# A change to a kernel

A Trainium2 kernel in raw Bass. Each change is traced through the code before it is run; then its result is given, and at the end why.

## The inputs

From the reference program:

~~~python
D_MODEL = 1024
BATCH = 1
SEQ = 256
DEPTH = 2
N_HEADS = 8
N_KV_HEADS = 2
HEAD_DIM = 64
GQA_GROUP = N_HEADS // N_KV_HEADS
ATTN_WIDTH = N_HEADS * HEAD_DIM
KV_WIDTH = N_KV_HEADS * HEAD_DIM
WINDOW = 128
BLOCK = 128
ROPE_THETA = 500000.0
ROT_DIM = HEAD_DIM // 4
POOL_SIZES = (2, 4, 8, 16)
POOL_WIDTH = D_MODEL // 2
POOL_GROUP = POOL_WIDTH // len(POOL_SIZES)
N_BRANCHES = 2
IN_WIDTH = ATTN_WIDTH + 2 * KV_WIDTH + POOL_WIDTH + N_BRANCHES * D_MODEL
D_FF = 2816
EPS = 1e-6
SSD_D_INNER = D_MODEL
SSD_HEADDIM = 64
SSD_HEADS = SSD_D_INNER // SSD_HEADDIM
SSD_GROUPS = 2
SSD_HPG = SSD_HEADS // SSD_GROUPS
SSD_STATE = 128
SSD_CONV = 4
SSD_CHUNK = 128
SSD_CONV_DIM = SSD_D_INNER + 2 * SSD_GROUPS * SSD_STATE
RET_HEADS = 4
RET_QK_DIM = 128
RET_HEAD_V = D_MODEL // RET_HEADS
RET_CHUNK = 128
ROPE_BASE = 10000.0
ATT_Q_HEADS = 16
ATT_KV_HEADS = 2
ATT_GROUP = ATT_Q_HEADS // ATT_KV_HEADS
ATT_HEAD_DIM = D_MODEL // ATT_Q_HEADS
ATT_BLOCK = 128
REL_BUCKETS = 32
def setup_inputs(seed=0):
    out = dict(first_inputs(seed))
    for name, value in second_inputs(seed + 1).items():
        if name != "x":
            out[name + "_2"] = value
    return out
def setup_inputs(seed=0):
    import zlib
    import numpy as np
    out = dict(_drawn_inputs(seed))
    spreads = {}
    factors = {'b_gate': 5.766, 'attn_sink': 8.0, 'attn_sinks_2': 6.973}
    for name, (base, spread) in spreads.items():
        noise = np.random.default_rng([zlib.crc32(name.encode()), seed]).standard_normal(out[name].shape)
        drawn = base * np.exp(spread * noise) if base else spread * noise
        out[name] = __import__('jax').numpy.asarray(drawn.astype(out[name].dtype))
    for name, factor in factors.items():
        out[name] = (out[name] * factor).astype(out[name].dtype)
    return out
~~~

## The kernel

This version passes the check below. Parts that the changes do not touch are left out, as marked.

~~~python
from contextlib import ExitStack
import numpy as np
import concourse.bass as bass
from concourse import mybir
ALU = mybir.AluOpType
ACT = mybir.ActivationFunctionType
AX = mybir.AxisListType
F32 = mybir.dt.float32
F32R = mybir.dt.float32r
ds = bass.ds
P = 128
EPS = 1e-6
SLOTS = 4
RAWS = 5
UNIT = 2048
# ... lines 16 to 66 left out
    last = {}
# ... lines 68 to 72 left out
        last=last,
# ... lines 74 to 80 left out
def build(nc, a):
    depth, dm, d_ff = a["ffn1_w1"].shape
    kd = dm // P
# ... lines 84 to 101 left out
    with ExitStack() as ctx:
# ... lines 103 to 106 left out
        w_hi = sb("w_hi", [P, SLOTS, UNIT], F32R)
        raw = sb("raw", [P, RAWS, UNIT])
        w_lo = nc.alloc_sbuf_tensor_at("w_lo", [P, RAWS, UNIT], F32R, offset=nc.sbuf_base - RAWS * UNIT * 4)
        h = sb("h", [P, 2, dm])
        xt = sb("xt", [P, kd, 2, 2 * P], F32R)
        xt_hi, xt_lo = xt[:, :, 0, :], xt[:, :, 1, :]
        yt_hi = sb("yt_hi", [P, kd, 2 * P], F32R)
        yt_lo = sb("yt_lo", [P, kd, 2 * P], F32R)
        after = nc.alloc_sbuf_tensor_at("after", [P, 16, 2, P], F32, offset=nc.sbuf_base - 2 * kd * 2 * P * 4)
# ... lines 116 to 180 left out
        S = dict(rows=view(2048, 2, 1536), padded=view(5120, 12, 2 * P + 3), z=view(2048, 2, dm), cb=view(4096, 2, 3 * P),
                 conv=lambda t: view(11776 + 256 * t if t < 10 else 9216 + 256 * (t - 10), 2 * P),
                 skip=view(7168, 2, dm), xdt=view(5120, 2, dm), gate=view(9728, 2, dm), seg=view(11776, 6, 2 * P), scaled=view(13312, dm),
                 y=view(7168, 2, dm))
# ... lines 185 to 197 left out
        raw_loaded = [sem(f"raw_loaded{s}") for s in range(RAWS)]
        hi_split = [sem(f"hi_split{s}") for s in range(SLOTS)]
        unit_split = [sem(f"unit_split{s}") for s in range(SLOTS)]
        unit_used = [sem(f"unit_used{s}") for s in range(SLOTS)]
# ... lines 202 to 280 left out
        def unit_count(pos):
            return pos % SLOTS, pos // SLOTS + 1
        def width(pos):
            return short.get(pos, UNIT)
        def raw_count(pos):
            return pos % RAWS, pos // RAWS + 1
        def used_count(pos, r=1):
# ... lines 288 to 331 left out
        def _(sp):
            def load(pos, parts):
                at, _ = raw_count(pos)
                if pos >= RAWS:
                    slot, n = used_count(pos - RAWS)
# ... lines 337 to 542 left out
                                                        da[:, :, hd:hd + 1].broadcast_to([P, 2, P]), ALU.mult) \
                                    .then_inc(after_ready, 1)
                            pool.wait_ge(mean_ready, mean_count(1, l, "s"))
                            nc.gpsimd.tensor_tensor(rp[:, :], ms[:, 2:4], minus_half[:, 0:2], ALU.pow) \
                                .then_inc(rs_ready, 1)
                        if block:
                            for r in range(2):
                                mean_scale(block, l, "post_" + name, r)
                if not block:
                    for r in range(2):
                        mean_scale(0, depth - 1, "final", r)
        @block_.tensor
        def _(pe):
            for s in range(SLOTS):
                pe.sem_inc(unit_used[s], 2)
            def product(x_hi, x_lo, kt, r, pos, w0, cols, out, start, stop):
                k, w = slice(r * P, (r + 1) * P), slice(w0, w0 + cols)
                hi, lo = w_hi[:, pos % SLOTS, w], w_lo[:, pos % RAWS, w]
                for n, (x, y) in enumerate(((x_hi, hi), (x_hi, lo), (x_lo, hi))):
                    last = nc.tensor.matmul(out, x[:, kt, k], y, start=start and n == 0, stop=stop and n == 2)
                return last
            def transposes(bank, src, c):
                for t in range(2):
                    for r in range(2):
                        last = nc.tensor.transpose(work[bank][:, (2 * t + r) * P:(2 * t + r + 1) * P],
                                                   src[:, r, c + t * P:c + (t + 1) * P], ident[:, :])
                return last
            def turn(block, l, name, src, pairs, wait):
                for i in pairs:
                    bank, n = count("work", block, l, name, i)
                    wait(i)
                    pe.wait_ge(work_read[bank], n)
                    transposes(bank, src, 2 * i * P).then_inc(work_filled[bank], 1)
            def turned(block, l, name, i):
                bank, n = count("work", block, l, name, i)
                pe.wait_ge(work_read[bank], n + 1)
            def turn_h(stage, r):
                banks = turn_banks(stage, r)
                for pair in range(4):
                    if stage and pair % 2 == 0:
                        pe.wait_ge(h_ready, h_count(stage, r, pair // 2))
                    elif pair == 0:
                        pe.wait_ge(x_loaded[r], 16)
                        pe.wait_ge(ident_loaded, 16)
                    for t in range(2):
                        kt = 2 * pair + t
                        last = nc.tensor.transpose(banks[pair][:, t * P:(t + 1) * P], h[:, r, kt * P:(kt + 1) * P],
                                                   ident[:, :])
                    last.then_inc(h_turned, 1)
            def first_chunk(stage, pos, out, early=lambda: None):
                turn_at = 4 if not stage else 7 if stages[stage] == (1, 0, "f1") else 6
                for r in range(2):
                    for q in range(2):
                        slot, n = unit_count(pos + q)
                        if stage or r:
                            pe.wait_ge(unit_split[slot], n + 1)
                        for t in range(4):
                            kt = 4 * q + t
                            if not stage and r == 0 and t == 0:
                                pe.wait_ge(first_split, q + 1)
                            if not stage and r == 0 and t == 2:
                                pe.wait_ge(unit_split[slot], n + 1)
                            if r == 0 and kt == turn_at:
                                turn_h(stage, 1)
                            if kt % 2 == 0:
                                pe.wait_ge(xt_ready, turn_count(stage, r, kt // 2))
                            last = product(xt_hi, xt_lo, kt, r, pos + q, t * 512, 512, out(r), kt == 0, kt == kd - 1)
                        last.then_inc(unit_used[slot], 1)
            def ffn(block, name, l):
                stage = number[block, l, name]
                u = first_unit[block, l, name]
                hidden_before = ffn_count(block, l, name, 4)
                steps_before = ffn_count(block, l, name, steps + 1)
                def gate_up_turned(pos, step, q):
                    slot, n = unit_count(pos + q)
                    pe.wait_ge(unit_split[slot], n + 1)
                    for s in range(2):
                        if q == 0 and step > 1:
                            pe.wait_ge((gate_added, up_added)[s], turned_count(block, l, name, step - 1))
                        elif q == 0 and s:
# ... lines 623 to 637 stand in the diff
                    pe.wait_ge(unit_split[slot], n + 1)
                    if q == 0:
                        pe.wait_ge(up_added, turned_count(block, l, name, steps - 2))
                    for t in range(4):
                        kt = 4 * q + t
                        last = product(xt_hi, xt_lo, kt, r, pos + q, t * 512, 512, work[2 + r],
                                       kt == 0, kt == kd - 1)
                    last.then_inc(unit_used[slot], 1)
                def turn_hidden():
                    pe.wait_ge(hidden_ready, hidden_before + 2)
                    for t in range(2):
                        for r in range(2):
                            last = nc.tensor.transpose(acc[3][:, (2 * t + r) * P:(2 * t + r + 1) * P],
                                                       hid[:, r, t * P:(t + 1) * P], ident[:, :])
                    last.then_inc(hidden_turned, 1)
                def turn_scale():
                    pe.wait_ge(rs_ready, norm_count(block, l, "pre_" + name, 1))
                    for r in range(2):
                        last = nc.tensor.transpose(acc[2][:, r * P:(r + 1) * P], rs[:, r:r + 1].broadcast_to([P, P]),
                                                   ident[:, :])
                    last.then_inc(spread_turned, 1)
                def turn_hidden_row(j, r):
                    pe.wait_ge(hidden_ready, hidden_before + (2 + (r + 1)))
                    if r == 0:
                        pe.wait_ge(hidden_split, steps_before + j)
                    for t in range(2):
                        last = nc.tensor.transpose(work[r][:, t * P:(t + 1) * P], hid[:, r, t * P:(t + 1) * P],
                                                   ident[:, :])
                    last.then_inc(hidden_turned, 1)
                def down_part(pos, r, c, k0, first=False, end=False):
                    slot, n = unit_count(pos)
                    for t in range(2):
                        last = product(yt_hi, yt_lo, k0 + t, r, pos, t * dm + c * half, half,
                                       acc[2 * r + c][:, :], first and t == 0, end and t == 1)
                    return last
                def down(pos, step, r, k0=0, first=False, end=False):
                    slot, n = unit_count(pos)
                    pe.wait_ge(unit_split[slot], n + 1)
                    pe.wait_ge(hidden_split, steps_before + (step + 1 + (r if step == steps - 1 else 0)))
                    last = down_part(pos, r, 0, k0, first, end)
                    if end:
                        last.then_inc(half_summed, 1)
                    down_part(pos, r, 1, k0, first, end).then_inc(unit_used[slot], 1)
                if name == "f1" and l + block == 0:
                    pe.wait_ge(heat_set, 1)
                    for _ in range(48):
                        nc.tensor.matmul(acc[3][:, 0:P], heat[:, :], heat[:, :], start=True, stop=True)
                    turn_h(stage, 0)
                first_chunk(stage, u, lambda r: work[2 + r][:, :])
                for j in range(steps - 2):
                    gate_up_turned(u + 2 + 3 * j, j + 1, 0)
                    if j == 0:
                        turn_hidden()
                        turn_scale()
                    if j == 0 and stage == 0:
                        pe.wait_ge(consts_loaded, 80)
                        nc.tensor.matmul(acc[1][0:16, 0:3 * P], field[0:32, 4096:4112], field[0:32, 4200:4584],
                                         start=True, stop=True).then_inc(table_ready, 1)
                    gate_up_turned(u + 2 + 3 * j, j + 1, 1)
                    if j == 0:
                        pe.wait_ge(spread_ready, ffn_index(block, l, name) + 1)
                    if j == 0 and stage == 0:
                        pe.wait_ge(table_ready, 2)
                    for r in range(2):
                        down(u + 4 + 3 * j, j, r, hidden_slot(j), j == 0)
                j = steps - 2
                for r in range(2):
                    for q in range(2):
                        gate_up_rows(u + 2 + 3 * j, q, r)
                turn_hidden_row(steps - 1, 0)
                down(u + 4 + 3 * j, j, 0)
                turn_hidden_row(steps - 1, 1)
                down(u + 3 * steps - 1, steps - 1, 0, 2, end=True)
                down(u + 4 + 3 * j, j, 1)
                slot, n = unit_count(u + 3 * steps - 1)
                pe.wait_ge(hidden_split, steps_before + (steps + 1))
                at = 3 if stage + 1 == len(stages) else 2 if stages[stage + 1][0] > block else block or name == "f2"
                if at == 0:
                    turn_h(stage + 1, 0)
                down_part(u + 3 * steps - 1, 1, 0, 2, end=True).then_inc(half_summed, 1)
# ... lines 718 to 722 left out
            def part(block, l, name, i, q, pos, r, x, kts=4, cols=512, units=2, turn_name=None):
# ... lines 724 to 728 left out
                for t in range(kts):
                    kt = kts * q + t
                    if turn_name and r == 0 and kt % 2 == 0:
                        turned(block, l, turn_name, kt // 2)
                    last = product(x[0], x[1], kt, r, pos, t * cols, cols, acc[2 * pair + r][:, 0:cols],
                                   kt == 0, q == units - 1 and t == kts - 1)
# ... lines 735 to 739 left out
            def project_out(block, l, pos):
                def rows(c, q, r, turn_name=None):
# ... lines 742 to 747 left out
                    for t in range(4):
                        kt = 4 * q + t
                        if turn_name and kt % 2 == 0:
                            turned(block, l, turn_name, kt // 2)
                        last = product(yt_hi, yt_lo, kt, r, u, t * 512, 512, acc[2 * r + c][:, :], kt == 0, kt == kd - 1)
# ... lines 753 to 767 left out
            def scores(block, l, g, r, q, k):
                cols = P * key_tiles(block, r)
                for i in range(0, 4, 2):
                    banks = [fill(block, l, f"scores{g}{r}", i + s) for s in range(2)]
                    for j in range(2):
                        for s in range(2):
                            half_rows = slice(64 * s, 64 * s + 64)
# ... lines 775 to 781 left out
            def probs_turned(block, l, g, r, e):
                nk = key_tiles(block, r)
                for hp in range(4):
                    bank, filled = fill(block, l, f"probsT{g}{r}", hp)
                    pe.wait_ge(probs_scaled, events(block, l, [8 * n for n in PASSES], 8 * g + 4 * r + hp + 1))
                    for s in range(2):
                        for kt in range(nk):
                            last = nc.tensor.transpose(bank[:, (s * nk + kt) * P:(s * nk + kt + 1) * P],
                                                       e(g, r, hp)[:, s, kt * P:(kt + 1) * P], ident[:, :])
                    last.then_inc(filled, 1)
            def values(block, l, g, r, e, v, kv):
# ... lines 793 to 795 left out
                for i in range(0, 4, 2):
                    for s in range(2):
                        turned(block, l, f"probsT{g}{r}", i + s)
                    for j in range(2):
                        for kt in range(nk):
                            for s in range(2):
                                pT = e(g, r, i + s).rearrange("p s n -> p (s n)")
                                last = nc.tensor.matmul(
                                    acc[2 * pair + i // 2][64 * s:64 * s + 64, j * 256 + r * P:j * 256 + (r + 1) * P],
                                    v[:, kt, kv(i) * 64:kv(i) * 64 + 64], pT[:, (j * nk + kt) * P:(j * nk + kt + 1) * P],
                                    start=kt == 0, stop=kt == nk - 1)
# ... lines 807 to 810 left out
            def mixer1(l):
                m = first_unit[0, l, "m"]
                xt, yt = (xt_hi, xt_lo), (yt_hi, yt_lo)
                upper = (yt_hi[:, 4:8, :], yt_lo[:, 4:8, :])
                pair, _ = count("chunks", 0, l, "q")
                def rows(name, i, q, r):
                    part(0, l, name, i, q, m + {"gate": 5 + 2 * i, "gate_b": 11, "br_p": 13 + i, "br_a": 15 + i}[name] + q, r,
                         upper if name == "br_a" else yt if name == "br_p" else xt, units=1 if name[:2] == "br" else 2)
# ... lines 819 to 822 left out
                project(0, l, "kv", 0, (m + 2,), xt, 8, 256)
                project(0, l, "p", 0, (m + 3, m + 4), xt)
# ... lines 825 to 877 left out
            def mixer2(l):
                m = first_unit[1, l, "m"]
                xt, yt = (xt_hi, xt_lo), (yt_hi, yt_lo)
                def chunk(name, c, first, x=xt, turn_name=None, **kw):
# ... lines 882 to 887 left out
                def half(name, c, q, first, r, x=xt, turn_name=None):
                    part(1, l, name, c, q, m + first + q, r, x, turn_name=turn_name)
                def both(name, c, q, first, x=xt, turn_name=None):
# ... lines 891 to 931 left out
                for i in range(4):
                    r, hp = divmod(i, 2)
                    bank, filled = fill(1, l, "ret", i)
                    for s in range(2):
                        hd = 2 * hp + s
                        turned(1, l, "decay", hd)
                        v = slice(hd * 256, hd * 256 + 256)
# ... lines 939 to 1025 left out
                def weigh(hd):
# ... lines 1027 to 1030 left out
                    c, v = (hd % 8) * 64, slice(hd * 64, hd * 64 + 64)
# ... lines 1032 to 1068 left out
        def _(act):
            def split(pos):
# ... lines 1071 to 1077 left out
                nc.scalar.copy(w_hi[:, slot, 0:n], raw[:, at, 0:n]).then_inc(hi_split[slot], 1)
            def split_half(pos, i):
                c = slice(i * UNIT // 2, (i + 1) * UNIT // 2)
# ... lines 1081 to 1084 left out
                nc.scalar.copy(w_hi[:, pos, c], raw[:, pos, c]).then_inc(hi_split[pos] if i else first_hi, 1)
# ... lines 1086 to 1120 left out
            def turn_hi_rows(stage, r, pairs):
                g = gain(stages[stage][2])
                banks = turn_banks(stage, r)
                for pair in pairs:
                    act.wait_ge(h_turned, turn_count(stage, r, pair))
                    for t in range(2):
                        kt = 2 * pair + t
                        last = nc.scalar.activation(xt_hi[:, kt, r * P:(r + 1) * P],
                                                    banks[pair][:, t * P:(t + 1) * P], ACT.Copy, scale=vec[:, g + kt:g + kt + 1])
# ... lines 1130 to 1293 left out
            def mixer1(l):
# ... lines 1295 to 1302 left out
                take(0, l, "q", 0, m + 1, [(slice(0, 512), lambda r: A["qk"][:, r, 0:512])])
                through(5)
                take(0, l, "kv", 0, m + 2, [(slice(0, P), lambda r: A["qk"][:, r, 512:640]),
                                            (slice(P, 2 * P), lambda r: A["v"][:, r, :])])
                through(6)
                take(0, l, "p", 0, m + 4, [(slice(0, 512), lambda r: A["p"][:, r, :])])
# ... lines 1309 to 1338 left out
            def mixer2(l):
# ... lines 1340 to 1347 left out
                def rows(name, c, last, dst, func=ACT.Copy):
                    take(1, l, name, c, m + last, [(slice(0, 512), lambda r: dst[:, r, c * 512:(c + 1) * 512])], func)
# ... lines 1350 to 1355 left out
                take(1, l, "akv", 0, m + 5, [(slice(0, P), lambda r: B["k"][:, r, :]),
                                             (slice(P, 2 * P), lambda r: B["v"][:, r, :]),
                                             (slice(2 * P, KV), lambda r: dt_x[:, r, :])])
# ... lines 1359 to 1388 left out
                turn_hi(1, l, "turn_r", range(4), yt_hi, 0, [gain("ret") + t for t in range(kd)])
# ... lines 1390 to 1476 left out
                turn_hi(1, l, "turn_s", range(4), yt_hi, 0, [gain("s") + t for t in range(kd)])
# ... lines 1478 to 1492 left out
        def _(dve):
            nc.vector.memset(heat[:, :], 0.0).then_inc(heat_set, 1)
            for s in range(SLOTS):
# ... lines 1496 to 1500 left out
            def split(pos):
# ... lines 1502 to 1507 left out
                nc.vector.tensor_tensor(w_lo[:, at, 0:n], raw[:, at, 0:n], w_hi[:, slot, 0:n].bitcast(F32),
                                        ALU.subtract).then_inc(unit_split[slot], 1)
            def split_half(pos, i):
                c = slice(i * UNIT // 2, (i + 1) * UNIT // 2)
                dve.wait_ge(hi_split[pos] if i else first_hi, 1 if i else pos + 1)
                nc.vector.tensor_tensor(w_lo[:, pos, c], raw[:, pos, c], w_hi[:, pos, c].bitcast(F32),
                                        ALU.subtract).then_inc(unit_split[pos] if i else first_split, 1)
            def turn_lo(block, l, name, pairs, hi, lo, k0, scale):
                for i in pairs:
                    bank, _ = count("work", block, l, name, i)
                    dve.wait_ge(hi_turned, count("split", block, l, name, i)[1])
                    for t in range(2):
                        k = 2 * i + t
                        s = vec[:, scale[k]:scale[k] + 1] if isinstance(scale, list) else scale
                        last = nc.vector.scalar_tensor_tensor(
                            lo[:, k0 + k, :], work[bank][:, t * 256:(t + 1) * 256], s,
                            hi[:, k0 + k, :].bitcast(F32), ALU.mult, ALU.subtract)
                    last.then_inc(work_read[bank], 1)
            def turn_lo_rows(stage, r, pairs):
                g = gain(stages[stage][2])
                banks = turn_banks(stage, r)
                for pair in pairs:
                    dve.wait_ge(xt_hi_ready, turn_count(stage, r, pair))
                    for t in range(2):
                        kt, k = 2 * pair + t, slice(r * P, (r + 1) * P)
                        last = nc.vector.scalar_tensor_tensor(
                            xt_lo[:, kt, k], banks[pair][:, t * P:(t + 1) * P], vec[:, g + kt:g + kt + 1],
                            xt_hi[:, kt, k].bitcast(F32), ALU.mult, ALU.subtract)
# ... lines 1536 to 1624 left out
            def ffn(block, name, l):
# ... lines 1626 to 1650 left out
                def hidden_row(r):
                    dve.wait_ge(hidden_hi, steps_before + (steps + r))
                    k = slice(r * P, (r + 1) * P)
# ... lines 1654 to 1709 left out
            def mask_scores(block, l, g, r, e, by_head, sink):
                cols = P * key_tiles(block, r)
                for hp in range(4):
# ... lines 1713 to 1715 left out
                    nc.vector.scalar_tensor_tensor(
                        piece, work[bank][:, :].rearrange("p (s n) -> p s n", s=2)[:, :, 0:cols], 64 ** -0.5,
                        by_head(r, slice(4 * (hp // 2) + hp % 2, 4 * (hp // 2) + hp % 2 + 3, 2)), ALU.mult, ALU.add).then_inc(work_read[bank], 1)
# ... lines 1719 to 1805 left out
            def mixer2(l):
# ... lines 1807 to 1898 left out
                turn_lo(1, l, "turn_r", range(4), yt_hi, yt_lo, 0, [gain("ret") + t for t in range(kd)])
# ... lines 1900 to 2005 left out
                def carry(g):
                    bank, n = count("work", 1, l, "mid", g)
                    dve.wait_ge(work_filled[bank], n)
                    c = slice(g * 512, (g + 1) * 512)
# ... lines 2010 to 2019 left out
                def skipped(g):
                    pair, _ = count("chunks", 1, l, "ys", g)
                    c = slice(g * 512, (g + 1) * 512)
# ... lines 2023 to 2027 left out
                def outputs(g):
                    c = slice(g * 512, (g + 1) * 512)
# ... lines 2030 to 2064 left out
                turn_lo(1, l, "turn_s", range(4), yt_hi, yt_lo, 0, [gain("s") + t for t in range(kd)])
# ... lines 2066 to 2097 left out
def constants():
# ... lines 2099 to 2104 left out
        return np.ascontiguousarray(both.reshape(2, P, 2, n).transpose(1, 0, 2, 3), dtype=f)
    band = np.where(np.abs(rows[:, None] - rows[None, :]) <= 128, 0.0, -1e30)
    window = np.zeros((4, 2 * P, 2 * P))
    for g, w in enumerate((2, 4, 8, 16)):
        for t in rows:
            lo, hi = max(t - w // 2, 0), min(t + w // 2, 2 * P)
            window[g, lo:hi, t] = 1.0 / (hi - lo)
# ... lines 2112 to 2161 left out
~~~

## The check

Each version is built for the chip and then run in the instruction-level simulator with its race detector on. The run must end, and the outputs must be finite and agree with the reference within bounds. A version can fail by a data race, a semaphore race, a deadlock, NaN or inf, wrong values, a read of memory that it has not written, or a refusal by the build. The simulator fills memory that was never written with NaN and refuses most reads of bytes that still belong to an earlier tile.

## Change 1, to the kernel above

~~~diff
--- before.py
+++ after.py
@@ -623,15 +623,16 @@
                             pe.wait_ge(hidden_ready, hidden_before + 2)
                         for i in range(2):
                             out = work[2 * s + i]
-                            for t in range(4):
-                                kt, w = 4 * q + t, slice(t * 512 + s * 256 + i * P, t * 512 + s * 256 + (i + 1) * P)
-                                hi, lo = w_hi[:, (pos + q) % SLOTS, w], w_lo[:, (pos + q) % RAWS, w]
-                                if kt:
-                                    nc.tensor.matmul(out[:, 0:2 * P], lo, xt[:, kt, 0, :], start=False, stop=False)
-                                last = nc.tensor.matmul(out, hi, xt[:, kt, :, :].rearrange("p a n -> p (a n)"),
-                                                        start=kt == 0, stop=kt == kd - 1)
-                                if not kt:
-                                    nc.tensor.matmul(out[:, 0:2 * P], lo, xt[:, kt, 0, :], start=False, stop=False)
+                            for low in ((False, True) if q == 0 else (True, False)):
+                                for t in range(4):
+                                    kt, w = 4 * q + t, slice(t * 512 + s * 256 + i * P, t * 512 + s * 256 + (i + 1) * P)
+                                    if low:
+                                        nc.tensor.matmul(out[:, 0:2 * P], w_lo[:, (pos + q) % RAWS, w], xt[:, kt, 0, :],
+                                                         start=False, stop=False)
+                                    else:
+                                        last = nc.tensor.matmul(out, w_hi[:, (pos + q) % SLOTS, w],
+                                                                xt[:, kt, :, :].rearrange("p a n -> p (a n)"),
+                                                                start=kt == 0, stop=kt == kd - 1)
                         last.then_inc(unit_used[slot], 1)
                 def gate_up_rows(pos, q, r):
                     slot, n = unit_count(pos + q)
~~~

### Trace

1. The diff has one hunk, in `gate_up_turned` on the PE queue.
   - The single `t` loop becomes a `low` loop around a `t` loop. For `q == 0` the order is four hi matmuls, then four lo matmuls. For `q == 1` it is four lo, then four hi.
   - `last` is assigned only in the hi branch.
   - `last.then_inc(unit_used[slot], 1)` is unchanged text.
   - Touched: `work[2*s+i]` (four PSUM banks), `w_hi[(pos+q)%4]`, `w_lo[(pos+q)%5]`, `xt`, and `unit_used[slot]`. No shape, slice or semaphore changes.

2. Operands. The stationary operand is `w_lo[:, .., w]` or `w_hi[:, .., w]`, 128 columns wide. For t=3, s=1, i=1 the slice is 1920 to 2048, inside UNIT = 2048. The lo matmul moves `xt[:, kt, 0, :]`, 256 columns, into `out[:, 0:256]`. The hi matmul moves 512 columns into `out`, 512 fp32 = 2048 bytes, one bank. All are F32R from SBUF into PSUM. These match the removed lines, so no new operand form appears.

3. Are the PSUM accumulation bits still right?
   - For q=0 the first matmul on each bank is hi with kt=0, `start=True`. It clears the bank's bits and writes all 512 columns. Hi with kt=1..3 adds with `start=False`. Then lo with kt=0..3 adds into columns 0:256, where the bits are set.
   - For q=1, lo with kt=4..7 adds first. Hi with kt=4..7 follows, and kt=7 carries `stop=True` as the last write to the bank.
   - The Trainium skill's PSUM page says a matmul without the first flag adds where the bit is set. Each bank is `work[2*s+i]`, one (s, i) pair per bank, so no other group's start clears it within the call. The sum has the same 16 terms as before, eight hi and eight lo, with only fp32 rounding order changed. Values are sound if the operands are intact.

4. Is `last` defined and correct for q=1? With `(True, False)` the low pass comes first and assigns nothing. The hi pass then assigns `last` at t=0..3. After s=1, i=1 it is the hi matmul with kt=7, the final instruction of the call. Its increment follows every read of `w_hi` and `w_lo` of unit pos+1, as the PE completes matmuls in program order. A consumer of the bank signalled through this increment would also see all lo terms. The q=1 half closes.

5. Is `last` correct for q=0? Take the final pair, s=1, i=1, in PE order:
   - hi t=0, hi t=1, hi t=2, hi t=3 (`last` is this one, slice 1920:2048 of `w_hi`);
   - lo t=0 (`w_lo` columns 384:512), lo t=1 (896:1024), lo t=2 (1408:1536), lo t=3 (1920:2048).

   `last.then_inc(unit_used[slot], 1)` attaches to the hi t=3 matmul object. The increment therefore fires when that matmul completes, while four matmuls that read `w_lo[:, pos % RAWS]` are still behind it. In the removed code kt=0 issued its lo after its hi, but `last` ended at hi t=3, and lo t=3 had gone before it. There the increment covered every lo read; here it does not.

6. Who writes those bytes after the increment? `w_lo` is placed at `offset=nc.sbuf_base - RAWS * UNIT * 4`, directly after `raw = sb("raw", [P, RAWS, UNIT])`. That is 5*2048*4 = 40960 bytes per partition, so `w_lo[:, k]` is the same memory as `raw[:, k]`. On the SP queue, `load(pos)` has `if pos >= RAWS: slot, n = used_count(pos - RAWS)` and targets `at = pos % RAWS`. The next tenant of a raw slot is thus gated by the used count of the unit five positions earlier.

7. Real numbers, with u = 0 for the first ffn, stage 0. `first_chunk` takes units 0 and 1. The call for j=0, q=0 has pos = u+2 = 2: `w_hi` slot 2, `w_lo`/`raw` slot 2, `unit_used[2]`. Unit 7 loads into raw slot 7 % 5 = 2, gated by `used_count(2)`, which is `unit_used[2]`. The one increment for unit 2 in this call is the early one. Once it lands, SP may start the DMA into `raw[:, 2]` while the PE still has to read `w_lo[:, 2]` at columns 384:512, 896:1024, 1408:1536 and 1920:2048.

8. Could another wait order the two?
   - The body of `used_count` and the wait in `load` are left out, but the call names unit `pos - RAWS`, and the only printed increment from unit 2's use is this one.
   - The next PE increments of `unit_used` are for unit 3 (`unit_used[3]`, in the q=1 call) and for unit 4. Loading unit 7 has no call that names either.
   - The next increment of `unit_used[2]` comes from unit 6, whose use is much later. Requiring it would contradict `used_count(pos - RAWS)`.
   - Nothing printed orders the four lo reads before the load.

9. Does the PE's in-order queue help? It orders the lo matmuls after the hi one, which is the wrong direction. The skill's PSUM page says an engine-attached increment fires on completion of its own instruction. Nothing about the later four is carried to SP. DMA first-byte latency may hide the overlap in time, but latency is not an ordering, and the race detector is on.

10. Is the hi side safe? The ACT copy into `w_hi[:, slot]` for unit 6 reuses slot 2. The last read of `w_hi[:, 2]` is hi t=3, the very instruction carrying the increment. That side closes.

11. Middle and last trips. Every j from 0 to steps-3 makes a q=0 call at pos = u+2+3j, so the exposure repeats in each of those steps, and each ffn call adds more. For u=0, j=1, pos=5: `raw` slot 0, gated load is unit 10, same shape. `gate_up_rows` and `first_chunk` use `product`, whose `last` is the n=2 matmul, truly the last, so they stay intact.

12. Deadlock: the number of increments is unchanged, one per call, and the waits at the call's head are untouched. The early increment can only release a waiter sooner, so no cycle is added.

13. Weighing. Accumulation, shapes, semaphore counts and the hi slots hold. The `unit_used` increment of every q=0 call now precedes four `w_lo` reads, and the SP load of unit pos+5 into the same bytes is released by it. This lack of order exists on every schedule. Wrong values would need the DMA to actually win, which is less likely than the detector reporting the unordered pair. The forecast is a data race between the PE's read of `w_lo` and the DMA write of `raw`, with a small allowance for the unseen body of `load`.

Verdict before the run: it fails with a data race (chance of passing: 7 in 100).

### Result

The version failed with a data race.

~~~text
RaceCondition: Single-core race (core 0)
WRITE(raw) without proper synchronization with prior op READ(w_lo_49) which is PE instruction #141, but this WRITE is only synchronized with PE instructions through #140. The current op is SDMA packets on HWDGE queue of SP (qSPDynamicHW) engines 0,1,2,3,4,5,6,7,8,9,10,11,12,13,14,15 (#24 on engine 0).
Prior Instruction I-1758 :  PE Matmult out=[dt.float32@work_set+1536:[[2048, 128], [1, 256]]] in=[dt.float32r@xt_set:[[4096, 128], [1, 256]], dt.float32r@w_lo_49_set+4480:[[10240, 128], [1, 128]]] start_tensor_calc=False stop_tensor_calc=False tile_size=(128, 128) tile_position=(0, 0) 
Current Instruction I-81 :  SP DMACopy wait:S[unit_used2]>=4 out=[dt.float32@raw_set+4096:[[10240, 128], [1, 1024]]] in=[dt.float32@ffn1_w2_dram_set+262144:[[1024, 128], [1, 1024]]] queue=qSPDynamicHW mode=Copy oob_is_err=True cce_op=AluOpType.bypass single_packet=False ant_dge_precooked=True  update:S[raw_loaded2]+=16
~~~

## Why change 1 failed

Another version passed the same check. Against the failing version:

~~~diff
--- before.py
+++ after.py
@@ -627,8 +627,8 @@
                                 for t in range(4):
                                     kt, w = 4 * q + t, slice(t * 512 + s * 256 + i * P, t * 512 + s * 256 + (i + 1) * P)
                                     if low:
-                                        nc.tensor.matmul(out[:, 0:2 * P], w_lo[:, (pos + q) % RAWS, w], xt[:, kt, 0, :],
-                                                         start=False, stop=False)
+                                        last = nc.tensor.matmul(out[:, 0:2 * P], w_lo[:, (pos + q) % RAWS, w],
+                                                                xt[:, kt, 0, :], start=False, stop=False)
                                     else:
                                         last = nc.tensor.matmul(out, w_hi[:, (pos + q) % SLOTS, w],
                                                                 xt[:, kt, :, :].rearrange("p a n -> p (a n)"),
~~~

In the `q == 0` order `(False, True)`, only the hi branch assigns `last`, so `last.then_inc(unit_used[slot], 1)` rides on hi t=3 with four lo matmuls behind it. It runs once per `s`. With `pe.sem_inc(unit_used[s], 2)`, the two increments for unit 2 take `unit_used[2]` from 2 to 4. That meets the DMA's `S[unit_used2]>=4` while the s=1, i=1 lo matmuls are outstanding.

The message fits: PE #140 is the last covered instruction, and #141 reads `w_lo` at 4480 = 2*2048 + 384 into `work` at 1536 = 3*512, which is lo t=0 of s=1, i=1. The DMA writes `raw` slot 2 from 4096 for 1024 columns, the same bytes, because `w_lo` is laid over `raw`.

The deciding rule is in the PSUM skill page: an engine-attached update fires on completion of its own instruction. The message shows the missing order.

The repair assigns the low matmul to `last`. The q=0 increments then ride on lo t=3, and for q=1 hi t=3 still ends the pass. With in-order matmul completion this cures the race.

On a chip the same order is missing and a lo weight read could get the new raw data. Whether DMA latency always hides it is not run, and no page settles it.

The trace in hindsight. The forecast was right, by the true cause. Step 5 decided it, and steps 6 and 7 led to the reported pair: raw slot 2 and columns 384:512.

False, one miscount repeated:
- Step 7, "The one increment for unit 2 in this call": `then_inc` stands inside `for s in range(2)`, so there are two, 2 to 4.
- Step 8, "the only printed increment from unit 2's use is this one": again two, the second meeting the wait for 4.
- Step 12, "one per call": two per call, though the number is indeed unchanged.

Steps 6 and 8 rested on the left-out bodies of `load` and `used_count`. The message settles that doubt with `S[unit_used2]>=4`. Step 10 did not have the ACT wait in print.

To carry over. When matmuls are regrouped around a release such as `last.then_inc(...)`, check for each order of the loop that `last` names the final reader of every buffer released or a matmul after it, and use the indentation to count how often the increment runs.
